# A change to a kernel

A Trainium2 kernel in Tile. Each change is traced through the code before it is run; then its result is given, and at the end why.

## The inputs

From the reference program:

~~~python
D_MODEL = 1024
BATCH = 1
SEQ = 2048
DEPTH = 1
CHUNK = 64
N_MIXERS = 4
N_HEADS = 16
HEAD_DIM = D_MODEL // N_HEADS
SB_BLOCK = 128
GMLP_BLOCK = 128
GMLP_WIDTH = 2 * D_MODEL
GMLP_GROUPS = 8
CONV_WIDTH = 3
BAND_CHUNKS = 8
REL_CLIP = 128
D_FF = -(-8 * D_MODEL // (3 * 256)) * 256
EPS = 1e-6
kernel_name = "hybrid_chunk_causal_trunk"
_drawn_inputs = setup_inputs
def setup_inputs(seed: int = 0) -> dict:
    key = jax.random.key(seed)
    ks = jax.random.split(key, 21)
    na, nb, ncv, nd = (_n_layers_of(m) for m in range(N_MIXERS))
    D = D_MODEL
    nrm = lambda k, shape: jax.random.normal(k, shape, jnp.float32)
    return {
        "x": nrm(ks[0], (BATCH, SEQ, D)),
        "c": nrm(ks[1], (BATCH, D)),
        "ada_w": _dense(ks[2], (DEPTH, D, 6 * D), D, 0.5),
        "ada_b": 0.02 * nrm(ks[3], (DEPTH, 6 * D)),
        "norm_g": 1.0 + 0.1 * nrm(ks[4], (DEPTH, 4, D)),
        "ffn_w_in": _dense(ks[5], (DEPTH, D, 2 * D_FF), D),
        "ffn_w_out": _dense(ks[6], (DEPTH, D_FF, D), D_FF),
        "sb_w_qkv": _dense(ks[7], (na, D, 3 * D), D),
        "sb_w_o": _dense(ks[8], (na, D, D), D),
        "sg_w_in": _dense(ks[9], (nb, D, 2 * GMLP_WIDTH), D),
        "sg_ln_g": 1.0 + 0.1 * nrm(ks[10], (nb, GMLP_WIDTH)),
        "sg_w_s": _dense(ks[11], (nb, GMLP_GROUPS, GMLP_BLOCK, GMLP_BLOCK), GMLP_BLOCK),
        "sg_bias": 1.0 + 0.1 * nrm(ks[12], (nb, GMLP_GROUPS, GMLP_BLOCK)),
        "sg_w_out": _dense(ks[13], (nb, GMLP_WIDTH, D), GMLP_WIDTH),
        "sc_w_in": _dense(ks[14], (ncv, D, 3 * D), D),
        "sc_conv_w": _dense(ks[15], (ncv, CONV_WIDTH, D), CONV_WIDTH),
        "sc_w_out": _dense(ks[16], (ncv, D, D), D),
        "cb_w_qkv": _dense(ks[17], (nd, D, 3 * D), D),
        "cb_rel_bias": 0.5 * nrm(ks[18], (nd, N_HEADS, 2 * REL_CLIP + 1)),
        "cb_w_o": _dense(ks[19], (nd, D, D), D),
    }
def setup_inputs(seed=0):
    import zlib
    import numpy as np
    out = dict(_drawn_inputs(seed))
    spreads = {}
    factors = {}
    for name, (base, spread) in spreads.items():
        noise = np.random.default_rng([zlib.crc32(name.encode()), seed]).standard_normal(out[name].shape)
        drawn = base * np.exp(spread * noise) if base else spread * noise
        out[name] = __import__('jax').numpy.asarray(drawn.astype(out[name].dtype))
    for name, factor in factors.items():
        out[name] = (out[name] * factor).astype(out[name].dtype)
    return out
~~~

## The kernel

This version passes the check below. Parts that the changes do not touch are left out, as marked.

~~~python
# ... lines 1 to 4 stand in the diff
from concourse.masks import make_identity
from concourse._compat import with_exitstack
F32 = mybir.dt.float32
F32R = mybir.dt.float32r
AF = mybir.ActivationFunctionType
ALU = mybir.AluOpType
PSUM = bass.MemoryType.PSUM
DRAM = bass.MemoryType.DRAM
P = 128
D = 1024
S = 2048
KC = D // P
NH = 16
HD = 64
NPAIR = NH // 2
BT = 512
NB = S // BT
FF = 2816
FC = FF // P
# ... lines 24 to 27 left out
RATE = (NPAIR * NB - AHEAD) / (NPAIR * (48 + 32 * DIAG_WEIGHT) - 24 - 8 * DIAG_WEIGHT)
VGAP = 2
BUFS = {
    "ht": 5, "whl": 4, "qt": 3, "kt": 7, "v": 7, "aT": 4, "qkn": 2, "wraw": 2,
    "tmp": 4, "w": 3, "a": 10,
}
ORDER_IN_SLOT = [
# ... lines 35 to 41 left out
def f32(ap):
    return ap.bitcast(F32)
@with_exitstack
def hybrid_trunk_kernel(
# ... lines 46 to 55 left out
    win: bass.AP,
    wout: bass.AP,
    out: bass.AP,
):
    nc = tc.nc
    const = ctx.enter_context(tc.tile_pool(name="const", bufs=1))
    dram = ctx.enter_context(tc.tile_pool(name="dram", bufs=1, space=DRAM))
# ... lines 63 to 68 left out
    mhalf = const.tile([P, 1], F32, name="mhalf")
    nc.vector.memset(mhalf, -0.5)
    g_eff = const.tile([P, 2, KC], F32, name="g_eff")
    shift = const.tile([P, 2, KC], F32, name="shift")
    c_act = const.tile([P, KC], F32, name="c_act")
    b_cols = const.tile([P, 4, KC], F32, name="b_cols")
    gc = const.tile([P, 2, KC], F32, name="gc")
    gate_rows = dram.tile([2, P, D], F32, name="gate_rows")
# ... lines 77 to 83 stand in the diff
        ms = pool.tile([P, 1], F32, name=f"{tag}_ms", tag="rms_ms", bufs=4)
        nc.vector.tensor_scalar(ms, ssq, 1.0 / D, EPS, op0=ALU.mult, op1=ALU.add)
# ... lines 86 to 95 stand in the diff
    ops = ctx.enter_context(tc.tile_pool(name="ops", bufs=2, space=PSUM))
    pps = ctx.enter_context(tc.tile_pool(name="pps", bufs=2, space=PSUM))
    ctx.enter_context(
        tc.manual_schedule(
            engines={nc.tensor.engine, nc.scalar.engine, nc.vector.engine, nc.gpsimd.engine}
        )
    )
    weights, keys, values, queries = {}, {}, {}, {}
    raws = {}
    def load_weights(p, t):
        raw = att.tile([P, KC, P], F32, name=f"wr{p}_{t}", tag="wraw", bufs=BUFS["wraw"])
        nc.sync.dma_start(raw, wqkv[p, t])
        raws[p, t] = raw
    def split_weights(p, t):
        raw = raws.pop((p, t))
        hl = att.tile([P, 2, KC, P], F32R, name=f"w{p}_{t}", tag="whl", bufs=BUFS["whl"])
        nc.scalar.copy(hl[:, 0], raw)
        nc.gpsimd.tensor_tensor(hl[:, 1], raw, f32(hl[:, 0]), op=ALU.subtract)
        weights[p, t] = hl
    def ada_load(seg, half, k0, n, tag, bufs):
        w = att.tile([P, n, BT], F32, name=f"aw{seg}_{half}_{k0}", tag=tag, bufs=bufs)
        nc.sync.dma_start(w, ada_w[seg, half, :, k0 : k0 + n])
        return w
    def ada_add(acc, w, k0, i, first):
        k = k0 + i
        scale = c_act[:, k : k + 1]
        if first:
            nc.vector.tensor_scalar(acc, w[:, i], scale, None, op0=ALU.mult)
        else:
            nc.vector.scalar_tensor_tensor(acc, w[:, i], scale, acc, op0=ALU.mult, op1=ALU.add)
    def ada_cols(sums, ps, half):
        for j in range(4):
            k = half * 4 + j
            for n, acc in enumerate(sums):
                nc.tensor.matmul(
                    ps[:, k : k + 1], acc[:, j * P : (j + 1) * P], ones[:, 0:1],
                    start=n == 0, stop=n == len(sums) - 1,
                )
    def ada_done(seg, ps, which, ks=slice(0, KC)):
        if seg % 3 == 0:
            nc.vector.tensor_tensor(
                shift[:, which, ks], ps, b_cols[:, 2 * which, ks], op=ALU.add
            )
            return
        sc = att.tile([P, KC], F32, name=f"sc{which}_{ks.start}", tag="sc", bufs=1)[:, ks]
        nc.vector.tensor_tensor(sc, ps, b_cols[:, 2 * which + 1, ks], op=ALU.add)
        nc.vector.scalar_tensor_tensor(
            g_eff[:, which, ks], sc, 1.0, gc[:, which, ks], op0=ALU.add, op1=ALU.mult
        )
    def late_modulation(segs, tag, n, ahead, waits, pool, ptag):
        chunks = [(seg, half, k0) for seg in segs for half in range(2) for k0 in range(0, KC, n)]
        loaded = []
        def load():
            if len(loaded) < len(chunks):
                loaded.append(ada_load(*chunks[len(loaded)], n, tag, BUFS[tag]))
        for _ in range(ahead):
            load()
        for at, (seg, half, k0) in enumerate(chunks):
            if ahead == 0 or at == 0:
                if ahead == 0:
                    load()
                for _ in range(waits):
                    yield
            if k0 == 0:
                acc = att.tile([P, BT], F32, name=f"aacc{seg}_{half}", tag="tmp", bufs=BUFS["tmp"])
            for i in range(n):
                ada_add(acc, loaded[at], k0, i, k0 + i == 0)
                yield
            if ahead:
                load()
            if k0 + n < KC:
                continue
            for _ in range(3):
                yield
            ps = pool.tile([P, BT], F32, name=f"ap{seg}_{half}", tag=ptag)
            if seg in (2, 5):
                g = seg // 3
                rows = att.tile([P, 2, BT], F32, name=f"gr{g}_{half}", tag="wraw", bufs=BUFS["wraw"])
                nc.sync.dma_start(rows, gate_consts[g : g + 1, half].to_broadcast((P, 2, BT)))
                nc.tensor.matmul(ps, ones, acc, start=True, stop=True)
                for _ in range(3):
                    yield
                nc.vector.tensor_tensor(rows[:, 0], ps, rows[:, 0], op=ALU.add)
                nc.vector.tensor_tensor(rows[:, 0], rows[:, 0], rows[:, 1], op=ALU.mult)
                nc.sync.dma_start(gate_rows[g, :, half * BT : (half + 1) * BT], rows[:, 0])
            else:
                ada_cols([acc], ps, half)
                yield
                sl = slice(4 * half, 4 * half + 4)
                ada_done(seg, ps[:, sl], 1, sl)
            yield
    x_tiles, x_norm, x_rstd = {}, {}, {}
    def x_load(b):
        for i in range(4):
            r0 = b * BT + i * P
            xt = att.tile([P, D], F32, name=f"x{b}_{i}", tag="v", bufs=BUFS["v"])
            nc.sync.dma_start(xt, x[r0 : r0 + P])
            x_tiles[b, i] = xt
    def x_square(b, i):
        xn = att.tile([P, D], F32, name=f"xn{b}_{i}", tag="kt", bufs=BUFS["kt"])
        x_norm[b, i] = xn
        x_rstd[b, i] = rms_scale(att, x_tiles[b, i], f"n0_{b}_{i}", junk=xn)
    def x_scale(b, i):
        nc.vector.tensor_scalar(
            x_norm[b, i], x_tiles.pop((b, i)), x_rstd.pop((b, i)), None, op0=ALU.mult
        )
    def x_turn(b, k):
        pt = tps.tile([P, BT], F32, name=f"xT{b}_{k}", tag="t")
        for i in range(4):
            nc.tensor.transpose(
                pt[:, i * P : (i + 1) * P], x_norm[b, i][:, k * P : (k + 1) * P], ident
            )
        return pt
    def modulate(hl, pt, which, k, name, how="aap"):
        full = att.tile([P, BT], F32, name=name, tag="tmp", bufs=BUFS["tmp"])
        gain, add = g_eff[:, which, k : k + 1], shift[:, which, k : k + 1]
        if how[0] == "a":
            nc.scalar.activation(full, pt, AF.Identity, bias=add, scale=gain)
        else:
            nc.vector.tensor_scalar(full, pt, gain, add, op0=ALU.mult, op1=ALU.add)
        if how[1] == "a":
            nc.scalar.copy(hl[:, 0], full)
        else:
            nc.vector.tensor_copy(hl[:, 0], full)
        eng = nc.gpsimd if how[2] == "p" else nc.vector
        eng.tensor_tensor(hl[:, 1], full, f32(hl[:, 0]), op=ALU.subtract)
    def h_load(p, b):
        h = []
        for k2 in range(KC // 2):
            ht = att.tile([P, 2, 2, BT], F32R, name=f"ht{p}_{b}_{k2}", tag="ht", bufs=BUFS["ht"])
            nc.sync.dma_start(f32(ht), h_s[b][:, 2 * k2 : 2 * k2 + 2])
            h += [ht[:, 0], ht[:, 1]]
        return h
    def project(p, b):
        h = h_load(p, b) if p > 0 else []
        begun = (p, b) == (0, 0)
        def first_norm(k):
            if k >= KC or begun:
                return
            if k % 2 == 0:
                ht = att.tile([P, 2, 2, BT], F32R, name=f"ht{p}_{b}_{k // 2}", tag="ht", bufs=BUFS["ht"])
                h.extend([ht[:, 0], ht[:, 1]])
                tiles.append(ht)
            modulate(h[k], x_turn(b, k), 0, k, f"hf{b}_{k}", HOW[b])
            if k % 2 == 1:
                nc.sync.dma_start(h_s[b][:, k - 1 : k + 1], f32(tiles[-1]))
        tiles = []
# ... lines 243 to 245 left out
        def product(t):
            w = weights[p, t]
            if begun:
                acc = first_acc[t]
            else:
                acc = pps.tile([P, BT], F32, name=f"pj{p}_{b}_{t}", tag="pj")
            ahead = b == NB - 1 and p + 1 < NPAIR
            for k in range(KC):
                if p == 0 and t == 1:
                    first_norm(k + 2)
                    if k == 0 and 0 < b < NB - 1:
                        x_load(b + 1)
                if p == 0 and t == 0 and 0 < b < NB - 1 and k >= 4:
                    x_square(b + 1, k - 4)
                if p == 0 and t == 2 and 0 < b < NB - 1 and k < 4:
                    x_scale(b + 1, k)
                if ahead and k == 0:
                    load_weights(p + 1, t)
                if ahead and k == 6:
                    split_weights(p + 1, t)
                if not begun:
                    mm3(acc, (w[:, 0, k], w[:, 1, k]), (h[k][:, 0], h[k][:, 1]), k == 0, k == KC - 1)
# ... lines 268 to 270 left out
            hl = att.tile([P, 2, BT], F32R, name=f"{tag}n{p}_{b}", tag="qkn", bufs=BUFS["qkn"])
# ... lines 272 to 275 left out
        kt = att.tile([P, 2, BT], F32R, name=f"kt{p}_{b}", tag="kt", bufs=BUFS["kt"])
# ... lines 277 to 283 left out
        qt = att.tile([P, 2, 2, BT], F32R, name=f"qt{p}_{b}", tag="qt", bufs=BUFS["qt"])
# ... lines 285 to 290 left out
        acc = yield from product(2)
        vT = att.tile([P, BT], F32, name=f"vT{p}_{b}", tag="tmp", bufs=BUFS["tmp"])
        nc.scalar.copy(vT, acc)
        for _ in range(VGAP):
            yield
        pt = pps.tile([P, 4, 2, HD], F32, name=f"vt{p}_{b}", tag="pj")
# ... lines 297 to 311 left out
    slices = 3 * KC + VGAP
# ... lines 313 to 331 left out
        for part in range(2):
# ... lines 333 to 351 left out
    def break_sticks(i, r):
        p, e, qb, sc = units[i]
        left, rest, a, n = sticks.pop((i, r))
# ... lines 355 to 372 left out
    def turn(i, j):
        p, e, qb, sc = units[i]
        rb0 = j if sc == qb else 0
        pt = tps.tile([P, BT], F32, name=f"t{i}_{j}", tag="t")
# ... lines 377 to 381 left out
    def split_high(i, j):
        p, e, qb, sc = units[i]
        t0 = j * P if sc == qb else 0
        pt = turned[i, j]
        if i >= whole_from:
            full = att.tile([P, BT], F32, name=f"aT{i}_{j}", tag="aT", bufs=BUFS["aT"])
# ... lines 388 to 391 left out
        hl = att.tile([P, 2, BT], F32R, name=f"aT{i}_{j}", tag="aT", bufs=BUFS["aT"])
        nc.scalar.copy(hl[:, 0, t0:], pt[:, t0:])
        halves[i, j] = hl, t0
    def split_low(i, j):
        if i >= whole_from:
            return
        hl, t0 = halves[i, j]
        pt = turned.pop((i, j))
# ... lines 400 to 402 left out
    def weigh_values(i, j):
        p, e, qb, sc = units[i]
        hl, t0 = halves.pop((i, j))
        if sc == qb and j == 0:
            accs[p, e, qb] = ops.tile([P, BT], F32, name=f"o{p}_{e}_{qb}", tag="o")
        acc = accs[p, e, qb]
        lhs = values[p, sc][:, j, e].rearrange("p a d -> p (a d)")
        if i >= whole_from:
            parts = [(f32(lhs), hl[:, t0:])]
        else:
            parts = [(lhs, hl[:, part, t0:]) for part in range(2)]
        for part, (vals, moving) in enumerate(parts):
            nc.tensor.matmul(
                acc[:, t0:], vals, moving,
                start=sc == qb and j == 0 and part == 0,
                stop=sc == 0 and j == 3 and part == len(parts) - 1,
            )
        if sc == 0 and j == 3:
            o = att.tile([P, BT], F32, name=f"os{p}_{e}_{qb}", tag="tmp", bufs=BUFS["tmp"])
            nc.scalar.copy(o, acc)
            for part in range(2):
                nc.sync.dma_start(
                    o_s[qb][part, p, e * HD : (e + 1) * HD], o[part * HD : (part + 1) * HD]
# ... lines 426 to 429 left out
    nc.scalar.activation(c_act, c_act, AF.Silu)
# ... lines 431 to 440 left out
    for k in range(KC):
        pt = x_turn(0, k)
        xT = att.tile([P, BT], F32, name=f"xTs{k}", tag="a", bufs=BUFS["a"])
        nc.scalar.copy(xT, pt)
        turned_x.append(xT)
    first_acc = {
        1: pps.tile([P, BT], F32, name="pj0_0_1", tag="pj"),
        0: pps.tile([P, BT], F32, name="pj0_0_0", tag="pj"),
        2: ops.tile([P, BT], F32, name="pj0_0_2", tag="o"),
    }
    first_h, stores = [], []
    for half in range(2):
        ks = slice(4 * half, 4 * half + 4)
        sums = {}
        for seg in (0, 1):
            sums[seg] = [
                att.tile([P, BT], F32, name=f"aacc{seg}_{half}_{o}", tag=tag, bufs=BUFS[tag])
                for o, tag in enumerate(("w", "a") if seg else ("w", "w"))
            ]
            for k0 in range(0, KC, 4):
                tag = "ht" if (half, seg, k0) == (1, 1, 4) else "qt"
                w = ada_load(seg, half, k0, 4, tag, BUFS[tag])
                for i in range(4):
                    ada_add(sums[seg][i % 2], w, k0, i, k0 + i < 2)
        for seg in (0, 1):
            ps = zps.tile([P, BT], F32, name=f"acol{seg}_{half}", tag="z")
            ada_cols(sums[seg], ps, half)
            ada_done(seg, ps[:, ks], 0, ks)
# ... lines 469 to 473 left out
        for k in range(4 * half, 4 * half + 4):
            if k % 2 == 0:
                ht = att.tile([P, 2, 2, BT], F32R, name=f"ht0_0_{k // 2}", tag="ht", bufs=BUFS["ht"])
                first_h += [ht[:, 0], ht[:, 1]]
            modulate(first_h[k], turned_x[k], 0, k, f"hf0_{k}", FIRST_HOW[half])
            if k % 2 == 1:
                stores.append((h_s[0][:, k - 1 : k + 1], f32(ht)))
# ... lines 481 to 486 left out
                x_scale(1, i)
        for k in range(4 * half, 4 * half + 4):
            for t in (1, 0, 2):
                w = weights[0, t]
                mm3(
                    first_acc[t], (w[:, 0, k], w[:, 1, k]),
                    (first_h[k][:, 0], first_h[k][:, 1]), k == 0, k == KC - 1,
# ... lines 494 to 502 stand in the diff
        now += 1
        for steps_left in list(beside):
            if next(steps_left, True):
                beside.remove(steps_left)
        while True:
            due = sorted(t for t in tasks if t[0] <= now)
            if not due:
                break
            tasks.remove(due[0])
            due[0][2](*due[0][3])
    banks = {"x": [(pps, "pj"), (pps, "pj"), (zps, "z"), (zps, "z")],
             "y": [(tps, "t"), (tps, "t"), (ops, "o"), (ops, "o")]}
    def bank(side, i, name):
        pool, tag = banks[side][i]
        return pool.tile([P, BT], F32, name=name, tag=tag)
    HALVES = [slice(0, BT), slice(BT, D)]
    def mean_square(ssq, tag):
        ms = att.tile([P, 1], F32, name=f"{tag}_ms", tag="rms_ms", bufs=4)
        nc.vector.tensor_scalar(ms, ssq[0], 1.0 / D, EPS, op0=ALU.mult, op1=ALU.add)
        ms2 = att.tile([P, 1], F32, name=f"{tag}_ms2", tag="rms_ms2", bufs=4)
        nc.vector.scalar_tensor_tensor(ms2, ssq[1], 1.0 / D, ms, op0=ALU.mult, op1=ALU.add)
# ... lines 524 to 526 left out
    def sum_squares(src, tag):
        junk = att.tile([P, BT], F32, name=f"{tag}_junk", tag="tmp", bufs=BUFS["tmp"])
        ssq = att.tile([P, 1], F32, name=f"{tag}_ssq", tag="rms_ssq", bufs=10)
        nc.scalar.activation(junk, src, AF.Square, accum_out=ssq)
        return ssq
    x1_tiles, x1_norm, y_ps, y_gated, y_ssq, y_rstd = {}, {}, {}, {}, {}, {}
    def x1_load(b, i):
        r0 = b * BT + i * P
        xt = att.tile([P, D], F32, name=f"xr{b}_{i}", tag="aT", bufs=BUFS["aT"])
        nc.sync.dma_start(xt, x[r0 : r0 + P])
        x1_tiles[b, i] = xt
    def y_square(b, i, half):
        acc = y_ps.pop((b, i, half))
        y_ssq[b, i, half] = sum_squares(acc, f"y{b}_{i}_{half}")
        t = att.tile([P, BT], F32, name=f"yt{b}_{i}_{half}", tag="a", bufs=BUFS["a"])
        nc.vector.tensor_tensor(t, acc, gate[half], op=ALU.mult)
        y_gated[b, i, half] = t
    def y_norm(b, i):
        y_rstd[b, i] = mean_square([y_ssq.pop((b, i, h)) for h in range(2)], f"y{b}_{i}")
    def x1_add(b, i):
        rstd, x1 = y_rstd.pop((b, i)), x1_tiles[b, i]
        for half, sl in enumerate(HALVES):
            nc.vector.scalar_tensor_tensor(
                x1[:, sl], y_gated.pop((b, i, half)), rstd, x1[:, sl], op0=ALU.mult, op1=ALU.add
            )
        r0 = b * BT + i * P
        nc.sync.dma_start(x1_s[r0 : r0 + P], x1)
    def x1_square(b, i):
        ssq = [sum_squares(x1_tiles[b, i][:, sl], f"x1{b}_{i}_{h}") for h, sl in enumerate(HALVES)]
        y_rstd[b, i] = mean_square(ssq, f"x1{b}_{i}")
    def x1_scale(b, i):
        rstd, x1 = y_rstd.pop((b, i)), x1_tiles.pop((b, i))
        for half, sl in enumerate(HALVES):
# ... lines 560 to 571 stand in the diff
            c0 = (k % 4) * P
# ... lines 573 to 586 stand in the diff
        nc.sync.dma_start(parts, o_s[b][:, k].rearrange("a p t -> p a t"))
        o_parts[b, k] = parts
    O_TAGS = [["kt"] * 3 + ["v"] * 3 + ["qkn"] * 2, ["kt"] * 4 + ["v"] * 4]
    def o_add(b, k):
        parts = o_parts.pop((b, k))
        o = att.tile([P, BT], F32, name=f"of{b}_{k}", tag="tmp", bufs=BUFS["tmp"])
        nc.vector.tensor_tensor(o, parts[:, 0], parts[:, 1], op=ALU.add)
        o_sum[b, k] = o
    def o_prep(b, k):
        o = o_sum.pop((b, k))
        tag = O_TAGS[b % 2][k]
        hl = att.tile([P, 2, BT], F32R, name=f"ohl{b}_{k}", tag=tag, bufs=BUFS[tag])
        nc.scalar.copy(hl[:, 0], o)
        nc.gpsimd.tensor_tensor(hl[:, 1], o, f32(hl[:, 0]), op=ALU.subtract)
        o_split[b, k] = hl
    w_o, wo_raw = {}, {}
    def wo_load(k):
        raw = att.tile([P, D], F32, name=f"wor{k}", tag="wraw", bufs=BUFS["wraw"])
        nc.sync.dma_start(raw, wo[k])
        wo_raw[k] = raw
    def wo_split(k):
        raw = wo_raw.pop(k)
        tag = "ht" if k < 5 else "whl"
        hl = att.tile([P, 2, D], F32R, name=f"wo{k}", tag=tag, bufs=BUFS[tag])
        nc.vector.tensor_copy(hl[:, 0], raw)
        nc.gpsimd.tensor_tensor(hl[:, 1], raw, f32(hl[:, 0]), op=ALU.subtract)
# ... lines 613 to 633 left out
    last = max(d for _, d in ORDER_IN_SLOT)
    weight = 0.0
    ahead_of_wo = lead_in()
    for s in range(4 * len(units) + last):
        if s % 4 == 0 and s // 4 < len(units):
            p, e, qb, sc = units[s // 4]
            project_to(slices * (steps.index((p, qb)) + 1) + 1)
        if s >= LATE_FROM and s % LATE_STEP == 0:
            next(late, None)
        if done == slices * len(steps) and s % WO_STEP == 0:
            next(ahead_of_wo, None)
        for stage, delay in ORDER_IN_SLOT:
            if stage == "proj":
                i = min(s // 4, len(units) - 1)
                weight += DIAG_WEIGHT if units[i][2] == units[i][3] else 1.0
                project_to(slices * AHEAD + weight * RATE * slices)
            elif 0 <= s - delay < 4 * len(units):
                stages[stage](*divmod(s - delay, 4))
    gate = []
    for half, sl in enumerate(HALVES):
        gate.append(att.tile([P, BT], F32, name=f"gate0_{half}", tag="w", bufs=BUFS["w"]))
        nc.sync.dma_start(gate[half], gate_rows[0, :, sl])
# ... lines 656 to 681 stand in the diff
        raw = raw_out.pop((b, half, g))
        hl = att.tile([P, 2, 2, BT], F32R, name=f"w2{b}_{half}_{g}", tag="ht", bufs=BUFS["ht"])
# ... lines 684 to 694 stand in the diff
                y_ps[b, i, half] = bank("x", 2 * (i % 2) + half, f"y{b}_{i}_{half}")
                for k in range(KC):
                    ts = slice(i * P, (i + 1) * P)
                    mm3(
                        y_ps[b, i, half], (o_split[b, k][:, 0, ts], o_split[b, k][:, 1, ts]),
                        (w_o[k][:, 0, sl], w_o[k][:, 1, sl]), k == 0, k == KC - 1,
                    )
                    tick()
                    n = 16 * i + 8 * half + k
                    if b + 1 < NB and n % 4 == 0 and n < 48:
                        if n // 4 < KC:
                            o_load(b + 1, n // 4)
                        if 2 <= n // 4 < KC + 2:
                            o_add(b + 1, n // 4 - 2)
                        if 3 <= n // 4 < KC + 3:
# ... lines 710 to 719 stand in the diff
            after(10, x1_square, b, i)
# ... lines 721 to 741 stand in the diff
        y = att.tile([P, BT], F32, name=f"ys{b}_{i}_{half}", tag="a", bufs=BUFS["a"])
        nc.vector.tensor_tensor(y, acc, gate2[half], op=ALU.mult)
        ys[b, i, half] = y
    def y2_norm(b, i):
# ... lines 746 to 752 stand in the diff
        rstd, t = end_rstd.pop((b, i)), x1_end.pop((b, i))
        for half, sl in enumerate(HALVES):
            y = ys.pop((b, i, half))
            nc.vector.scalar_tensor_tensor(
                t[:, sl], y, rstd, t[:, sl], op0=ALU.mult, op1=ALU.add
            )
# ... lines 759 to 766 stand in the diff
        ts = slice(i * P, (i + 1) * P)
# ... lines 768 to 818 stand in the diff
                for f in (2 * g, 2 * g + 1):
                    for i in range(4):
                        add_out(b, half, f, i)
                    if f % 2 == 0:
# ... lines 823 to 835 stand in the diff
                        add_out(b, half, f, i)
                    after(1, y2_take, b, half, i)
                    after(1, y2_norm, b, i)
                    after(3, finish_tokens, b, i)
                continue
            for i in range(4):
                after(1 + i, y2_take, b, half, i)
# ... lines 843 to 849 stand in the diff
    import numpy as np
    import concourse.bacc as bacc
    from concourse.bass_utils import run_bass_kernel_spmd as run
    get = lambda n: np.asarray(inputs[n])
    cols = lambda a: a.reshape(-1, KC, P).transpose(2, 0, 1)
    bias = get("ada_b")[0].reshape(6, D)
    gains = get("norm_g")[0]
    laid = {
# ... lines 858 to 860 left out
        "ada_b_cols": cols(bias[[0, 1, 3, 4]]),
        "g_cols": cols(gains[[0, 2]]),
        "gate_consts": np.stack([bias[[2, 5]], gains[[1, 3]]]).reshape(2, 2, 2, BT).transpose(1, 2, 0, 3),
        "wqkv": get("sb_w_qkv")[0].reshape(KC, P, 3, NPAIR, P).transpose(3, 2, 1, 0, 4),
        "wo": get("sb_w_o")[0].reshape(KC, P, D),
        "win": get("ffn_w_in")[0].reshape(KC, P, 2, FC, P).transpose(3, 1, 2, 0, 4),
        "wout": get("ffn_w_out")[0].reshape(FC // 2, 2, P, 2, BT).transpose(3, 0, 2, 1, 4),
    }
    nc = bacc.Bacc("TRN2", target_bir_lowering=False, num_devices=1, dynamic_dma_scratch_size=1024)
    arrays, args = {}, []
    for name, a in laid.items():
        a = np.ascontiguousarray(a)
        arrays[f"in_{name}"] = a
        args.append(
            nc.dram_tensor(f"in_{name}", a.shape, mybir.dt.from_np(a.dtype), kind="ExternalInput").ap()
        )
    args.append(nc.dram_tensor("out", (S, D), F32, kind="ExternalOutput").ap())
    with tile.TileContext(nc) as tc:
        hybrid_trunk_kernel(tc, *args)
    r = run(nc, [arrays], core_ids=[0])
    return r.results[0]["out"].reshape(1, S, D)
~~~

## The check

Each version is built for the chip and then run in the instruction-level simulator with its race detector on. The run must end, and the outputs must be finite and agree with the reference within bounds. A version can fail by a data race, a semaphore race, a deadlock, NaN or inf, wrong values, a read of memory that it has not written, or a refusal by the build. The simulator fills memory that was never written with NaN and refuses most reads of bytes that still belong to an earlier tile. Tile gives a tile its slot at its first write; tiles of one tag take their slots in the order in which the code first writes them, while other ready work may be reordered; a deadlock over slots is found when the kernel is built.

## Change 1, to the kernel above

~~~diff
--- before.py
+++ after.py
@@ -1,4 +1,5 @@
 from contextlib import ExitStack
+from itertools import count
 import concourse.bass as bass
 import concourse.tile as tile
 from concourse import mybir
@@ -77,7 +78,9 @@
     h_s = [dram.tile([P, KC, 2, BT], F32, name=f"h_s{b}") for b in range(NB)]
     o_s = [dram.tile([2, NPAIR, P, BT], F32, name=f"o_s{b}") for b in range(NB)]
     x1_s = dram.tile([S, D], F32, name="x1_s")
-    h2_s = [dram.tile([P, KC, 2, BT], F32, name=f"h2_s{b}") for b in range(NB)]
+    h2_s = [dram.tile([P, KC, BT], F32, name=f"h2_s{b}") for b in range(NB)]
+    h2_t = [dram.tile([P, 4, KC // 2, BT], F32, name=f"h2_t{s}") for s in range(NB // 2)]
+    act_s = [dram.tile([P, FC, 2, BT], F32, name=f"act_s{b}") for b in range(NB)]
     def rms_scale(pool, src, tag, junk):
         ssq = pool.tile([P, 1], F32, name=f"{tag}_ssq", tag="rms_ssq", bufs=10)
         nc.scalar.activation(junk, src, AF.Square, accum_out=ssq)
@@ -86,10 +89,10 @@
         rstd = pool.tile([P, 1], F32, name=f"{tag}_rstd", tag="rms_rstd", bufs=4)
         nc.gpsimd.tensor_tensor(rstd, ms, mhalf, op=ALU.pow)
         return rstd
-    def mm3(acc, lhs, rhs, first, last):
-        nc.tensor.matmul(acc, lhs[0], rhs[0], start=first, stop=False)
-        nc.tensor.matmul(acc, lhs[0], rhs[1], start=False, stop=False)
-        nc.tensor.matmul(acc, lhs[1], rhs[0], start=False, stop=last)
+    def mm3(acc, lhs, rhs, first, last, **kw):
+        nc.tensor.matmul(acc, lhs[0], rhs[0], start=first, stop=False, **kw)
+        nc.tensor.matmul(acc, lhs[0], rhs[1], start=False, stop=False, **kw)
+        nc.tensor.matmul(acc, lhs[1], rhs[0], start=False, stop=last, **kw)
     att = ctx.enter_context(tc.tile_pool(name="att", bufs=2))
     zps = ctx.enter_context(tc.tile_pool(name="zps", bufs=2, space=PSUM))
     tps = ctx.enter_context(tc.tile_pool(name="tps", bufs=2, space=PSUM))
@@ -494,9 +497,10 @@
                 )
     late = late_modulation((2,), "wraw", 2, 0, 3, pps, "pj")
     tasks = []
+    serial = count()
     now = 0
     def after(slices, fn, *args):
-        tasks.append((now + slices, len(tasks), fn, args))
+        tasks.append((now + slices, next(serial), fn, args))
     beside = []
     def tick():
         nonlocal now
@@ -560,12 +564,6 @@
             n = att.tile([P, BT], F32, name=f"x1n{b}_{i}_{half}", tag="a", bufs=BUFS["a"])
             nc.vector.tensor_scalar(n, x1[:, sl], rstd, None, op0=ALU.mult)
             x1_norm[b, i, half] = n
-    h2 = {b: [] for b in range(NB)}
-    def h2_tile(b, k2):
-        tag = "qt" if k2 < 3 else "whl"
-        ht = att.tile([P, 2, 2, BT], F32R, name=f"h2t{b}_{k2}", tag=tag, bufs=BUFS[tag])
-        h2[b] += [ht[:, 0], ht[:, 1]]
-        return ht
     def h2_turn(b, k):
         pt = tps.tile([P, BT], F32, name=f"h2T{b}_{k}", tag="t")
         for i in range(4):
@@ -573,14 +571,11 @@
             nc.tensor.transpose(
                 pt[:, i * P : (i + 1) * P], x1_norm[b, i, k // 4][:, c0 : c0 + P], ident
             )
-        if b == 0:
-            if k % 2 == 0:
-                h2_tile(b, k // 2)
-            modulate(h2[b][k], pt, 1, k, f"h2f{b}_{k}")
-        else:
-            hl = att.tile([P, 2, BT], F32R, name=f"h2{b}_{k}", tag="aT", bufs=BUFS["aT"])
-            modulate(hl, pt, 1, k, f"h2f{b}_{k}")
-            nc.sync.dma_start(h2_s[b][:, k], f32(hl))
+        full = att.tile([P, BT], F32, name=f"h2f{b}_{k}", tag="tmp", bufs=BUFS["tmp"])
+        nc.scalar.activation(
+            full, pt, AF.Identity, bias=shift[:, 1, k : k + 1], scale=g_eff[:, 1, k : k + 1]
+        )
+        nc.sync.dma_start(h2_s[b][:, k], full)
     o_parts, o_sum, o_split = {}, {}, {}
     def o_load(b, k):
         parts = att.tile([P, 2, BT], F32, name=f"op{b}_{k}", tag="wraw", bufs=BUFS["wraw"])
@@ -656,26 +651,107 @@
     for step in ahead_of_wo:
         pass
     x1_load(0, 0)
-    raw_in, w_in, raw_out, w_out = {}, {}, {}, {}
-    def in_load(b, f):
-        if (b, f) == (0, 0):
-            raw = []
-            for t in range(2):
-                raw.append(att.tile([P, KC, P], F32, name=f"wir0_0_{t}", tag="wraw", bufs=BUFS["wraw"]))
-                nc.sync.dma_start(raw[t], win[f, :, t])
+    H4 = KC // 2
+    PRODUCTS = [1, 5, 6, 3, 7, 2, 4]
+    PAIRS = [(1, 5), (6, 3), (7, 2), (4,)]
+    RIGHT_TAGS = [
+        ("kt", "kt"), ("kt", "v"), ("v", "v"), ("qt",), ("qt",), ("qt",),
+        ("kt", "kt"), ("kt", "kt"), ("v", "v"), ("v", "v"),
+        ("whl",), ("whl",), ("whl",), ("whl",),
+    ]
+    sums_t = {}
+    def sums_load(s, kt):
+        if s == 0:
+            t = att.tile([P, 4, BT], F32, name=f"ts{s}_{kt}", tag="qt", bufs=BUFS["qt"])
+            parts = t[:, 0:2], t[:, 2:4]
         else:
-            both = att.tile([P, 2, KC, P], F32, name=f"wir{b}_{f}", tag="whl", bufs=BUFS["whl"])
-            nc.sync.dma_start(both, win[f])
-            raw = [both[:, 0], both[:, 1]]
-        raw_in[b, f] = raw
-    def in_split(b, f, t):
-        raw = raw_in[b, f][t]
-        hl = att.tile([P, 2, KC, P], F32R, name=f"wi{b}_{f}_{t}", tag="ht", bufs=BUFS["ht"])
-        nc.scalar.copy(hl[:, 0], raw)
-        nc.vector.tensor_tensor(hl[:, 1], raw, f32(hl[:, 0]), op=ALU.subtract)
-        w_in[b, f, t] = hl
+            parts = [
+                att.tile([P, 2, BT], F32, name=f"ts{s}_{kt}_{j}", tag="aT", bufs=BUFS["aT"])
+                for j in range(2)
+            ]
+        for j, part in enumerate(parts):
+            nc.sync.dma_start(part, h2_s[2 * s + j].rearrange("p (h k) t -> p k h t", h=2)[:, kt])
+        sums_t[s, kt] = parts
+    def sums_make(s, kt):
+        (r0, r1), sub = sums_t[s, kt], ALU.subtract
+        nc.gpsimd.tensor_tensor(r1[:, 1], r1[:, 1], r1[:, 0], op=sub)
+        nc.gpsimd.tensor_tensor(r1[:, 0], r1[:, 0], r0[:, 0], op=sub)
+        nc.gpsimd.tensor_tensor(r0[:, 0], r1[:, 1], r0[:, 0], op=ALU.add)
+        nc.gpsimd.tensor_tensor(r0[:, 1], r0[:, 1], r0[:, 0], op=sub)
+    def sums_store(s, kt):
+        r0, r1 = sums_t.pop((s, kt))
+        nc.sync.dma_start(h2_t[s][:, 0:2, kt], r0)
+        nc.sync.dma_start(h2_t[s][:, 2:4, kt], r1)
+    def right_source(s, product, k2):
+        lo, hi = slice(2 * k2, 2 * k2 + 2), slice(H4 + 2 * k2, H4 + 2 * k2 + 2)
+        return {
+            1: h2_s[2 * s][:, lo], 2: h2_s[2 * s][:, hi], 3: h2_s[2 * s + 1][:, hi],
+            4: h2_t[s][:, 1, lo], 5: h2_t[s][:, 2, lo], 6: h2_t[s][:, 0, lo], 7: h2_t[s][:, 3, lo],
+        }[product]
+    right_raw, right = {}, {}
+    def right_load(s, m):
+        product, k2 = PRODUCTS[m // 2], m % 2
+        src = right_source(s, product, k2)
+        if s == 0:
+            raw = att.tile([P, 2, BT], F32, name=f"rr{s}_{m}", tag="aT", bufs=BUFS["aT"])
+            nc.sync.dma_start(raw, src)
+            right_raw[s, m] = [raw[:, 0], raw[:, 1]]
+            return
+        right_raw[s, m] = []
+        for j in range(2):
+            raw = att.tile([P, BT], F32, name=f"rr{s}_{m}_{j}", tag="a", bufs=BUFS["a"])
+            nc.sync.dma_start(raw, src[:, j])
+            right_raw[s, m].append(raw)
+    def right_split(s, m):
+        raw = right_raw.pop((s, m))
+        product, k2 = PRODUCTS[m // 2], m % 2
+        tags = RIGHT_TAGS[m]
+        if len(tags) == 2:
+            parts = [
+                att.tile([P, 2, BT], F32R, name=f"r{s}_{m}_{j}", tag=t, bufs=BUFS[t])
+                for j, t in enumerate(tags)
+            ]
+        else:
+            t = att.tile([P, 2, 2, BT], F32R, name=f"r{s}_{m}", tag=tags[0], bufs=BUFS[tags[0]])
+            parts = [t[:, 0], t[:, 1]]
+        for j, hl in enumerate(parts):
+            nc.scalar.copy(hl[:, 0], raw[j])
+            nc.vector.tensor_tensor(hl[:, 1], raw[j], f32(hl[:, 0]), op=ALU.subtract)
+            right[s, product, 2 * k2 + j] = hl
+    groups = [(s, f) for s in range(NB // 2) for f in range(FC)]
+    left_raw, left_sum, left = {}, {}, {}
+    def left_load(n):
+        for t, tag in enumerate(("wraw", "qkn")):
+            raw = att.tile([P, KC, P], F32, name=f"wi{n}_{t}", tag=tag, bufs=BUFS[tag])
+            nc.sync.dma_start(raw, win[groups[n][1], :, t])
+            left_raw[n, t] = raw
+    def left_make(n, pair):
+        g, u = left_raw[n, 0], left_raw[n, 1]
+        g_lo, g_hi, u_lo, u_hi = g[:, :H4], g[:, H4:], u[:, :H4], u[:, H4:]
+        tag = "whl" if (n, pair) == (0, 0) else "ht"
+        hl = att.tile([P, 2, 2, H4, P], F32R, name=f"l{n}_{pair}", tag=tag, bufs=BUFS[tag])
+        def summed(name, a, b, op):
+            t = att.tile([P, H4, P], F32, name=f"ls{n}_{name}", tag="tmp", bufs=BUFS["tmp"])
+            nc.gpsimd.tensor_tensor(t, a, b, op=op)
+            left_sum[n, name] = t
+            return t
+        sources = {
+            1: lambda: g_lo,
+            5: lambda: summed(5, u_lo, u_hi, ALU.add),
+            6: lambda: summed(6, left_sum.pop((n, 5)), g_lo, ALU.subtract),
+            3: lambda: summed(3, g_hi, left_sum.pop((n, 6)), ALU.subtract),
+            7: lambda: summed(7, g_lo, u_lo, ALU.subtract),
+            2: lambda: g_hi,
+            4: lambda: u_hi,
+        }
+        for j, product in enumerate(PAIRS[pair]):
+            src = sources[product]()
+            nc.scalar.copy(hl[:, j, 0], src)
+            nc.vector.tensor_tensor(hl[:, j, 1], src, f32(hl[:, j, 0]), op=ALU.subtract)
+            left[n, product] = hl[:, j]
+    w_out, raw_out = {}, {}
     def out_load(b, half, g):
-        raw = att.tile([P, 2, BT], F32, name=f"w2r{b}_{half}_{g}", tag="whl", bufs=BUFS["whl"])
+        raw = att.tile([P, 2, BT], F32, name=f"w2r{b}_{half}_{g}", tag="qt", bufs=BUFS["qt"])
         nc.sync.dma_start(raw, wout[half, g])
         raw_out[b, half, g] = raw
     def out_split(b, half, g):
@@ -684,11 +760,14 @@
         nc.scalar.copy(hl[:, 0], raw)
         nc.vector.tensor_tensor(hl[:, 1], raw, f32(hl[:, 0]), op=ALU.subtract)
         w_out[b, half, g] = hl
-    def h2_load(b):
-        for k2 in range(KC // 2):
-            ht = h2_tile(b, k2)
-            nc.sync.dma_start(f32(ht), h2_s[b][:, 2 * k2 : 2 * k2 + 2])
-    beside.append(late_modulation((3, 4), "qt", 4, 3, 3, ops, "o"))
+    ACT_TAGS = ["kt"] * 7 + ["v"] * 7 + ["aT"] * 4 + ["qkn"] * 2 + ["wraw"] * 2
+    act = {}
+    def act_load(b, f):
+        tag = ACT_TAGS[f]
+        hl = att.tile([P, 2, BT], F32R, name=f"act{b}_{f}", tag=tag, bufs=BUFS[tag])
+        nc.sync.dma_start(f32(hl), act_s[b][:, f])
+        act[b, f] = hl
+    beside.append(late_modulation((3, 4, 5), "qt", 4, 3, 3, ops, "o"))
     for b in range(NB):
         for i in range(4):
             for half, sl in enumerate(HALVES):
@@ -710,10 +789,21 @@
                             o_prep(b + 1, n // 4 - 3)
                     if n % 16 == 8 and (b, i) != (NB - 1, 3):
                         x1_load(*divmod(4 * b + i + 1, 4))
-                    if b == NB - 1 and i == 3 and half == 1 and k in (2, 4):
-                        in_split(0, 0, k // 2 - 1)
-                    if b == NB - 1 and i == 0 and n == 8:
-                        in_load(0, 0)
+                    if b == NB - 2 and n >= 44 and n % 5 == 4:
+                        kt = (n - 44) // 5
+                        sums_load(0, kt)
+                        after(8, sums_make, 0, kt)
+                        after(14, sums_store, 0, kt)
+                    if b == NB - 1:
+                        if n == 2:
+                            left_load(0)
+                        if n == 12:
+                            left_load(1)
+                        if n % 8 == 4 and n < 56:
+                            right_load(0, n // 8)
+                            after(6, right_split, 0, n // 8)
+                        if n == 46:
+                            left_make(0, 0)
                 after(1, y_square, b, i, half)
             after(2, y_norm, b, i)
             after(7, x1_add, b, i)
@@ -721,21 +811,7 @@
             after(16, x1_scale, b, i)
         for k in range(KC):
             after(19 + H2_STEP * k, h2_turn, b, k)
-    act, gu, w2acc, ys, ys_ssq, x1_end, end_rstd = {}, {}, {}, {}, {}, {}, {}
-    ACT_TAGS = ["kt"] * 7 + ["v"] * 7 + ["aT"] * 4 + ["qkn"] * 2 + ["wraw"] * 2
-    gate_sg, gate_full = {}, {}
-    def act_silu(b, f):
-        sg = att.tile([P, BT], F32, name=f"sg{b}_{f}", tag="tmp", bufs=BUFS["tmp"])
-        nc.scalar.activation(sg, gu.pop((b, f, 0)), AF.Silu)
-        gate_sg[b, f] = sg
-    def act_mult(b, f):
-        full = att.tile([P, BT], F32, name=f"af{b}_{f}", tag="a", bufs=BUFS["a"])
-        nc.vector.tensor_tensor(full, gu.pop((b, f, 1)), gate_sg.pop((b, f)), op=ALU.mult)
-        tag = ACT_TAGS[f]
-        hl = att.tile([P, 2, BT], F32R, name=f"act{b}_{f}", tag=tag, bufs=BUFS[tag])
-        nc.scalar.copy(hl[:, 0], full)
-        nc.vector.tensor_tensor(hl[:, 1], full, f32(hl[:, 0]), op=ALU.subtract)
-        act[b, f] = hl
+    w2acc, ys, ys_ssq, x1_end, end_rstd = {}, {}, {}, {}, {}
     def y2_take(b, half, i):
         acc = w2acc.pop((b, half, i))
         ys_ssq[b, i, half] = sum_squares(acc, f"ys{b}_{i}_{half}")
@@ -746,7 +822,7 @@
         end_rstd[b, i] = mean_square([ys_ssq.pop((b, i, h)) for h in range(2)], f"ys{b}_{i}")
     def x1_reload(b, i):
         r0 = b * BT + i * P
-        t = att.tile([P, D], F32, name=f"xe{b}_{i}", tag="v", bufs=BUFS["v"])
+        t = att.tile([P, D], F32, name=f"xe{b}_{i}", tag="whl", bufs=BUFS["whl"])
         nc.sync.dma_start(t, x1_s[r0 : r0 + P])
         x1_end[b, i] = t
     def finish_tokens(b, i):
@@ -759,8 +835,6 @@
         r0 = b * BT + i * P
         nc.sync.dma_start(out[r0 : r0 + P], t)
     gate2 = []
-    side = "x"
-    other = {"x": "y", "y": "x"}
     GO = FC // 2
     def add_out(b, half, f, i):
         hl = w_out[b, half, f // 2][:, :, f % 2]
@@ -768,51 +842,109 @@
         mm3(w2acc[b, half, i], (act[b, f][:, 0, ts], act[b, f][:, 1, ts]),
             (hl[:, 0], hl[:, 1]), f == 0, f == FC - 1)
         tick()
+    def keep(src, name, tag):
+        t = att.tile([P, BT], F32, name=name, tag=tag, bufs=BUFS[tag])
+        nc.scalar.copy(t, src)
+        return t
+    def put_act(s, f, j, full):
+        hl = att.tile([P, 2, BT], F32R, name=f"ao{s}_{f}_{j}", tag="aT", bufs=BUFS["aT"])
+        nc.scalar.copy(hl[:, 0], full)
+        nc.gpsimd.tensor_tensor(hl[:, 1], full, f32(hl[:, 0]), op=ALU.subtract)
+        nc.sync.dma_start(act_s[2 * s + j][:, f], f32(hl))
+    got = {}
+    def taken(n, product, banks_of):
+        s, f = groups[n]
+        x, y, w = banks_of
+        if product == 1:
+            got[n, 1] = keep(x, f"p1_{n}", "a")
+        elif product == 5:
+            got[n, 5] = keep(y, f"p5_{n}", "w")
+        elif product == 6:
+            got[n, 6] = keep(x, f"p6_{n}", "w")
+        elif product == 3:
+            gate1 = got[n, 6]
+            nc.vector.tensor_tensor(gate1, y, gate1, op=ALU.add)
+            nc.scalar.activation(gate1, gate1, AF.Silu)
+        elif product == 7:
+            up1 = got[n, 5]
+            nc.vector.tensor_tensor(up1, x, up1, op=ALU.add)
+        elif product == 2:
+            gate0 = got[n, 1]
+            nc.vector.tensor_tensor(gate0, w, gate0, op=ALU.add)
+            nc.scalar.activation(gate0, gate0, AF.Silu)
+            gate1, up1 = got[n, 6], got.pop((n, 5))
+            nc.gpsimd.tensor_tensor(gate1, gate1, up1, op=ALU.mult)
+        else:
+            full = got.pop((n, 1))
+            nc.vector.tensor_tensor(full, x, full, op=ALU.mult)
+            put_act(s, f, 1, got.pop((n, 6)))
+            put_act(s, f, 0, full)
+    left_make(0, 1)
+    for m in range(7, 10):
+        right_load(0, m)
+    for n, (s, f) in enumerate(groups):
+        banks_of = [bank("x", at, f"s{at}_{n}") for at in (n % 2, 2, 3)]
+        at_end = f == FC - 1
+        for at, product in enumerate(PRODUCTS):
+            acc = banks_of[{1: 0, 6: 0, 7: 0, 4: 0, 5: 1, 3: 1, 2: 2}[product]]
+            for k in range(H4):
+                hl, r = left[n, product], right[s, product, k]
+                mm3(acc, (hl[:, 0, k], hl[:, 1, k]), (r[:, 0], r[:, 1]),
+                    k == 0 and product in (1, 5, 2), k == H4 - 1, skip_group_check=True)
+                tick()
+                t = 4 * at + k
+                if n == 0:
+                    if t in (0, 4):
+                        left_make(0, 2 + t // 4)
+                    if t % 2 == 0 and t < 14:
+                        right_split(0, 7 + t // 2)
+                        if 10 + t // 2 < 14:
+                            right_load(0, 10 + t // 2)
+                if t == 3 and n + 2 < len(groups):
+                    left_load(n + 2)
+                if n + 1 < len(groups) and t % 8 == 2:
+                    left_make(n + 1, t // 8)
+                if s == 0 and 3 <= f < 3 + H4:
+                    if t == 5:
+                        sums_load(1, f - 3)
+                    if t == 17:
+                        sums_make(1, f - 3)
+                    if t == 25:
+                        sums_store(1, f - 3)
+                if s == 0 and at_end and t >= 2 and t % 2 == 0:
+                    m = t // 2 - 1
+                    right_load(1, m)
+                if s == 0 and at_end and t >= 8 and t % 2 == 0:
+                    right_split(1, t // 2 - 4)
+                if s == 1 and f == 0 and t < 8 and t % 2 == 0:
+                    right_split(1, 10 + t // 2)
+                    if t == 0:
+                        right_load(1, 13)
+                if n + 1 == len(groups):
+                    if t == 13:
+                        out_load(0, 0, 0)
+                    if t == 15:
+                        out_load(0, 0, 1)
+                    if t == 23:
+                        out_split(0, 0, 0)
+                    if t in (6, 7, 8):
+                        act_load(0, t - 6)
+            after(1, taken, n, product, banks_of)
+    for half, sl in enumerate(HALVES):
+        gate2.append(att.tile([P, BT], F32, name=f"gate1_{half}", tag="w", bufs=BUFS["w"]))
+        nc.sync.dma_start(gate2[half], gate_rows[1, :, sl])
+    for f in range(3, FC):
+        act_load(0, f)
     for b in range(NB):
-        if b == 0:
-            in_load(0, 1)
-        for f in range(FC):
-            for t in range(2):
-                acc = bank(side, 2 * (f % 2) + t, f"gu{b}_{f}_{t}")
-                gu[b, f, t] = acc
-                hl = w_in.pop((b, f, t))
-                for k in range(KC):
-                    mm3(acc, (hl[:, 0, k], hl[:, 1, k]), (h2[b][k][:, 0], h2[b][k][:, 1]),
-                        k == 0, k == KC - 1)
-                    tick()
-                    if k == 1 and t == 0:
-                        if f + 2 < FC:
-                            in_load(b, f + 2)
-                        elif f + 2 == FC:
-                            out_load(b, 0, 0)
-                        else:
-                            out_load(b, 0, 1)
-                    if k == 4:
-                        if f + 1 < FC:
-                            in_split(b, f + 1, t)
-                        elif t == 1:
-                            out_split(b, 0, 0)
-            after(1, act_silu, b, f)
-            after(2, act_mult, b, f)
-            if b == 0 and f == 1:
-                beside.append(late_modulation((5,), "ht", 4, 0, 8, ops, "o"))
-            if b == 0 and f == 12:
-                assert not beside
-                for half, sl in enumerate(HALVES):
-                    gate2.append(att.tile([P, BT], F32, name=f"gate1_{half}", tag="w", bufs=BUFS["w"]))
-                    nc.sync.dma_start(gate2[half], gate_rows[1, :, sl])
-        if b + 1 < NB:
-            h2_load(b + 1)
         for half in range(2):
-            use = other[side] if half == 0 else side
             for i in range(4):
-                w2acc[b, half, i] = bank(use, i, f"y2{b}_{half}_{i}")
+                w2acc[b, half, i] = bank("yx"[half], i, f"y2{b}_{half}_{i}")
             for g in range(GO):
                 n = half * GO + g
                 if n + 2 < 2 * GO:
                     out_load(b, *divmod(n + 2, GO))
                 elif b + 1 < NB:
-                    in_load(b + 1, n + 2 - 2 * GO)
+                    out_load(b + 1, 0, n + 2 - 2 * GO)
                 closing = b == NB - 1 and half == 1
                 if closing and g >= GO - 2:
                     continue
@@ -823,13 +955,15 @@
                         if n + 1 < 2 * GO:
                             out_split(b, *divmod(n + 1, GO))
                         elif b + 1 < NB:
-                            in_split(b + 1, 0, 0)
+                            out_split(b + 1, 0, 0)
                     elif closing and g == GO - 3:
                         out_split(b, half, GO - 1)
-                    elif n + 1 == 2 * GO and b + 1 < NB:
-                        in_split(b + 1, 0, 1)
+                    if half == 1 and b + 1 < NB and f >= 1:
+                        act_load(b + 1, f - 1)
                 if half == 1 and 5 <= g < 9:
                     x1_reload(b, g - 5)
+            if half == 1 and b + 1 < NB:
+                act_load(b + 1, FC - 1)
             if closing:
                 for i in range(4):
                     for f in range(FC - 4, FC):
@@ -843,7 +977,6 @@
         for i in range(4) if b + 1 < NB else ():
             after(5, y2_norm, b, i)
             after(10 + 2 * i, finish_tokens, b, i)
-        side = other[side]
     while tasks:
         tick()
 def kernel(**inputs):
~~~

### Trace

1. Hunks in diff order.
 - `count` import: names only.
 - `h2_s` becomes `[P, KC, BT]`; DRAM `h2_t` and `act_s` are new.
 - `mm3` takes `**kw`; task serials come from `count()`.
 - `h2_tile` goes; `h2_turn` writes a `tmp` tile and stores it to `h2_s`.
 - `in_load`/`in_split` go. New `sums_*`, `right_*`, `left_*` use tags `qt`, `aT`, `a`, `kt`, `v`, `whl`, `wraw`, `qkn`, `ht`, `tmp`. `out_load` moves from `whl` to `qt`; `act_load` is new.
 - The side task becomes `late_modulation((3, 4, 5), "qt", 4, 3, 3, ops, "o")`; before, it covered (3, 4) and segment 5 ran later with tag `ht`.
 - The output-projection loop gains `sums_load`, `left_load`, `right_load`, `left_make(0, 0)`.
 - `act_silu`/`act_mult` go; `taken`, `keep`, `put_act` and the seven-product loop over banks pj, z, z arrive. `x1_reload` moves to `whl`; the second product reads `act_load` tiles.

2. Is the seven-product algebra right? With A = (g_lo, g_hi; u_lo, u_hi), the left sums are 5 = u_lo+u_hi, 6 = that − g_lo, 3 = g_hi − that, 7 = g_lo − u_lo. `sums_make` gives r1[1] = B22−B12, r1[0] = B12−B11, r0[0] = r1[1]+B11 = T2, r0[1] = B21−T2 = −T4. `sums_store` puts T2, −T4, T1, T3 at indices 0 to 3, and `right_source` reads 6→0, 4→1, 5→2, 7→3. Bank x accumulates P1, P1+P6, +P7, then A22·(−T4), which is up for the first block. Bank y holds P5, then P5+P3; adding the kept P1+P6 gives gate for the second block. w + kept P1 is gate for the first; x + kept P5 is up for the second. The algebra holds.

3. Do starts and reads in PSUM hold? `k == 0 and product in (1, 5, 2)` starts x, y and w once each. The Trainium skill says a matmul without the first flag adds where the written bit is set, so products 6, 3, 7, 4 add. Each `after(1, taken, ...)` fires after the first `mm3` of the next product, which writes a different bank: P1 read during 5 (y), P5 during 6 (x), x during 3 (y), y during 7 (x), x during 2 (w), w during 4 (x), x during the next group's other pj slot. No GpSimd instruction in `taken` or `put_act` touches PSUM: it multiplies `gate1` and `up1`, which are SBUF. Closed.

4. Do the sizes fit the tags? Left tiles are 2·2·4·128·4 = 8192 bytes, as are `ht` and `whl` tiles. `qt` sums are 4·512·4 = 8192, equal to `qt`. `wraw` and `qkn` raws are 4096, `summed` tiles 2048 as `tmp`. No tag grows.

5. Are the DRAM sums written before being read? `sums_load(0, kt)` runs at b=2, n=44, 49, 54, 59, that is ticks 173 to 188. `h2_turn(1, k)` fires at 128+19+H2_STEP·k. `H2_STEP` is left out; any step up to 5 is early enough. `right_load(0, 2)`, the first `h2_t` reader, is at b=3, n=20 (tick 213); the last store is at 188+14 = 202. Fine for such a step.

6. Are right-tile slots free during b=3? `o_split(3, *)` holds four `kt` and four `v`; m=0, 1, 2 take three `kt` and three `v`. m=3 to 5 take the three `qt`. m=6 splits on the tick of n=58 and needs two `kt`: `o_split(3, 0)` and `(3, 1)` are last read at n=56 and 57. `left_make(0, 0)` takes the fourth `whl`, since `wo_split` holds three. Closed.

7. The side task next: does segment 5's tile
`rows = att.tile([P, 2, BT], ..., tag="wraw", bufs=BUFS["wraw"])`
share its two slots safely with `o_load`, which also uses `wraw`? Each `tick()` advances the generator once, so call T happens in tick T, and T = 64b + n + 1; that tick precedes the actions of the same n.
 Calls 1–3 are the waits. A half of segments 3 and 4 takes 8 add calls, 3 gaps, one for `ada_cols`, one for `ada_done`: 13. Halves start at calls 4, 17, 30, 43. Segment 5 half 0 starts at 56: adds 56–63, gaps 64–66, `rows` DMA and matmul at 67, Vector add and multiply at 70. Half 1 starts at 71: adds 71–78, gaps 79–81, `rows` DMA at 82, Vector add at 85.

8. Half 0: call 67 is b=1, n=2. Live `wraw`: only `op2_0` (loaded at n=0). One slot is free, and call 70 (n=5) reads it. `op2_1`, coded at n=4, waits for the rows store; no reader of it comes before that. Closed for half 0.

9. Half 1: call 82 is b=1, n=17; call 85 is n=20. The `o_load(b + 1, n // 4)` lines give `op2_3` at n=12 and `op2_4` at n=16. `o_add(b + 1, n // 4 - 2)` reads `op2_2` at n=16, `op2_3` at n=20, `op2_4` at n=24. At n=17 the two slots therefore belong to `op2_3` and `op2_4`, both written earlier in code order than `rows`. The load of `gr1_1` needs `op2_3` released, by `nc.vector.tensor_tensor(o, parts[:, 0], parts[:, 1], op=ALU.add)` of `o_add(2, 3)`.

10. Which comes first on Vector? In the loop, `tick()` stands before `n = 16 * i + 8 * half + k` and before `o_add`. So call 85, in the tick of n=20, issues `nc.vector.tensor_tensor(rows[:, 0], ps, rows[:, 0], op=ALU.add)` ahead of `o_add(2, 3)` of that n. Can Vector take them in the other order? `tc.manual_schedule(engines={... nc.vector.engine ...})` names Vector, so its instructions keep code order. The Trainium skill also describes the Vector queue as strict FIFO. The cycle is: rows add waits for the rows DMA; that DMA waits for a `wraw` slot; the slot waits for `o_add(2, 3)`; that instruction stands behind the rows add on Vector.

11. Could the count be off by one, which would put the add at n=21? The three gaps after the rows DMA are calls 82, 83, 84, since the DMA, matmul and first gap yield share call 82; the generator is appended just before the loop, and the loop has one tick per k. The add is at 85 = 64+20+1. The other way out, `op2_4` yielding its slot, fails because its reader is at n=24. The earlier version covered only (3, 4) here and had no `rows` tile in this loop.

12. Remaining places, briefly. `left_load(n + 2)` reuses `wraw`/`qkn` after `left_make(n, ...)` of the previous group; its readers come earlier in code. `act_load(0, ...)` takes `kt`, whose early right tiles serve product 1 and are last read at t=2 of the last group, while the loads are at t=6 to 8. Nothing there is met sooner.

13. Weighing: one fault, in the moved segment 5, independent of timing because both parties are on the in-order Vector queue and the slot count is two. It is met during b=1, and the build's slot scheduling should find it. The remaining doubt is whether manual scheduling binds Vector to code order as its argument suggests. The forecast is a deadlock over the `wraw` slots.

Verdict before the run: it deadlocks (chance of passing: 10 in 100).

### Result

The version deadlocked.

~~~text
DeadlockException: Deadlock detected!
Tile gr1_1_18487 (needed by I-18488, InstDMACopy from kernel.py::177) is waiting for a slot of tag 'wraw' of pool 'att' (bufs=2); all of that tag's slots are held by op2_3_18446, op2_4_18476.
Tile xr2_0_18801 (needed by I-18802, InstDMACopy from kernel.py::540) is waiting for a slot of tag 'aT' of pool 'att' (bufs=4); all of that tag's slots are held by xr1_0_18302, xr1_1_18416, xr1_2_18559, xr1_3_18698.
Tile h2T0_3_18606 (needed by I-18607, InstMatmult from kernel.py::571) is waiting for a slot of tag 't' of pool 'tps' (bufs=2); all of that tag's slots are held by h2T0_1_18529, h2T0_2_18579.
If the tiles on a line above must be live at the same time, raise bufs= for their tag or give some of them another tag.
  line 1011, in kernel: with tile.TileContext(nc) as tc:
~~~

## Trying a fix

Steps 9 and 10 found it: gr1_1 lacks a wraw slot beside op2_3 and op2_4. Segment 5 needs the whl slot that wo5 to wo7 leave free. The same slip: act0_14 to act0_17 fill aT before put_act of group 43 is issued; one tick must bring it forward.

~~~diff
--- before.py
+++ after.py
@@ -174,5 +174,6 @@
             if seg in (2, 5):
                 g = seg // 3
-                rows = att.tile([P, 2, BT], F32, name=f"gr{g}_{half}", tag="wraw", bufs=BUFS["wraw"])
+                rtag = "whl" if seg == 5 else "wraw"
+                rows = att.tile([P, 2, BT], F32, name=f"gr{g}_{half}", tag=rtag, bufs=BUFS[rtag])
                 nc.sync.dma_start(rows, gate_consts[g : g + 1, half].to_broadcast((P, 2, BT)))
                 nc.tensor.matmul(ps, ones, acc, start=True, stop=True)
@@ -931,4 +932,5 @@
                         act_load(0, t - 6)
             after(1, taken, n, product, banks_of)
+    tick()
     for half, sl in enumerate(HALVES):
         gate2.append(att.tile([P, BT], F32, name=f"gate1_{half}", tag="w", bufs=BUFS["w"]))
~~~

The fourth whl slot is free until left_make(0, 0), and 4096 bytes fit its 8192, so the rows load no longer waits for o_add. The added tick issues the last taken before the act loads; otherwise its Scalar copy would wait for aT tiles whose matmuls need out_split, coded later on Scalar. Segment 2 keeps wraw. The remaining risk lies in tmp pressure, the left-out schedule constants and numerical bounds, none of which the stopped build has tested. Chance of passing: 77 in 100.

The patched version passed the check.

The run confirms that the two edits together build and pass; neither was tested alone, so the added `tick()` is not proven by it, and the patched version was not run on a chip. The patch cures the fault: segment 5 stays in the loop. It gives up the spare `whl` slot there and codes the late loads behind `put_act`. In "one tick must bring it forward", "must" is too strong: loading the `aT` tiles later would do. "Segment 5 needs the whl slot" is too strong as well: any order that codes `o_add(2, 3)` ahead of the rows add would also break that cycle.

## Why change 1 failed

A tile's first write may wait for a slot only if the instruction that frees the slot does not depend on that write, for example through data, through the order in which tiles of one tag take their slots, or by standing behind it, or behind an instruction that needs it, on an in-order engine. The order comes from `manual_schedule` naming Vector. Before the change, segment 5 ran in the feed-forward loop with tag `ht` for its weights, where no `o_load` competed for `wraw`.

The same rule covers `aT` after the group loop: there Scalar's copy in `put_act` would stand ahead of the copy in `out_split` on which the holders' matmuls depend. The message does not reach that cycle; it follows from the code. Before the change, no `act_load` took those slots.

On a chip. The build stops while the instructions are being ordered, so no program exists and nothing reaches a chip.

The trace in hindsight. The forecast was right. Steps 7 to 10 decided it, and their calls, trips and holders recount correctly.

Step 3 is false where it says that each `after(1, taken, ...)` fires after the first `mm3` of the next product: group 43's product 4 has no next product, and in the failing version its `taken` fires in the first tick of `add_out`, behind the late `act_load` calls. The bank written there is still a different one, but this is the late `put_act` of the `aT` cycle.

Step 12 is false where it says of `left_load(n + 2)` that "its readers come earlier in code". For n=0, `left_load(2)` is coded at t=3, while `left_make(0, 3)`, which reads `u_hi` from the `qkn` tile of group 0, is coded at t=4. It closes no cycle, since `left_make(0, 3)` needs nothing from that load.

Step 13's "one fault" is also false by the code, though no run showed the second alone. In the failing version the four `aT` loads of `act_load` are coded before the last group's `put_act`, and their readers come only after an `out_split` that stands behind it on Scalar. In the patched version the added `tick()` codes that `put_act` first.

Step 5 rested on the left-out `H2_STEP`. The deadlock agrees with Vector keeping code order under manual scheduling, which step 13 left in doubt.

To carry over. When a generator stepped once per tick is lengthened or moved beside another loop, or loads are coded ahead of tasks still pending, find the trip at which each slot is taken and list who holds that tag then. Check whether the holder's last reader, or anything it depends on, is coded on an in-order engine after an instruction that waits for the new tile.
